# A change to a kernel

A Trainium2 kernel in Tile. Each change is traced through the code before it is run; then its result is given, and at the end why.

## The inputs

From the reference program:

~~~python
D_MODEL = 1024
BATCH = 1
SEQ = 512
DEPTH = 2
DEC_BATCH = 1
DEC_SEQ = 512
PAST_LEN = 128
RET_WIDTH = D_MODEL // 2
RET_HEADS = 4
RET_HEAD_DIM = RET_WIDTH // RET_HEADS
HY_WIDTH = D_MODEL // 4
POOL_WIDTH = D_MODEL // 4
POOL_GROUPS = 4
POOL_GROUP_DIM = POOL_WIDTH // POOL_GROUPS
POOL_WINDOWS = (2, 4, 8, 16)
IN_WIDTH = 4 * RET_WIDTH + 3 * HY_WIDTH + POOL_WIDTH
CHUNK = 128
ROPE_THETA = 10000.0
HY_ORDER = 2
HY_EMB_BANDS = 16
HY_EMB_DIM = 1 + 2 * HY_EMB_BANDS
HY_FILTER_HIDDEN = 64
HY_MIN_DECAY = math.log(1e-2) / 1.5
HY_MAX_DECAY = math.log(1e-2) / 0.3
D_FF = 2816
PLE_DIM = 256
EPS = 1e-6
kernel_name = "hybrid_retention_hyena_pool_encoder"
~~~

The reference program's inputs, by name, type and shape:

~~~text
x_prompt: float32 [1, 512, 1024]
x_sample: float32 [1, 512, 1024]
p_prompt: float32 [2, 1, 512, 256]
p_sample: float32 [2, 1, 512, 256]
norm_mix: float32 [2, 1024]
w_in: float32 [2, 1024, 3072]
ret_decay_fwd: float32 [2, 4]
ret_decay_bwd: float32 [2, 4]
ret_gn: float32 [2, 512]
hy_short_conv: float32 [2, 3, 768]
hy_w1: float32 [2, 33, 64]
hy_b1: float32 [2, 64]
hy_freq: float32 [2, 64]
hy_w2: float32 [2, 64, 64]
hy_b2: float32 [2, 64]
hy_w3: float32 [2, 64, 1024]
hy_bias: float32 [2, 2, 256]
pool_w: float32 [2, 4, 64, 64]
pool_scale: float32 [2, 256]
w_out: float32 [2, 1024, 1024]
norm_ffn: float32 [2, 1024]
ffn_w_up: float32 [2, 1024, 5632]
ffn_conv: float32 [2, 3, 2816]
ffn_w_down: float32 [2, 2816, 1024]
ple_w: float32 [2, 256, 1024]
ple_gate_w: float32 [2, 1024, 1024]
ple_norm: float32 [2, 1024]
norm_final: float32 [1024]
~~~

## The kernel

This version passes the check below. Parts that the changes do not touch are left out, as marked.

~~~python
from contextlib import ExitStack
import numpy as np
import concourse.bass as bass
import concourse.tile as tile
from concourse import mybir
from concourse._compat import with_exitstack
F32 = mybir.dt.float32
F16 = mybir.dt.float16
ACTF = mybir.ActivationFunctionType
ALU = mybir.AluOpType
PSUM = bass.MemoryType.PSUM
DRAM = bass.MemoryType.DRAM
T = 512
DM = 1024
NB = DM // 128
DEPTH = 2
HEADS = 4
DFF = 2816
NPAIR = DFF // 128
PARTS = [(0, 6), (6, 12), (12, 17), (17, 22)]
HYW = 256
EPS = 1e-6
WS = 64.0
QS = 8.0
PS = 8.0
VS = 4.0
MIXS = 16.0
FFS = 8.0
RS = 64.0
LAG = 5
PLAIN = 3
EARLY = "pl1"
LAT = {
    "cs": (0.9, 8.0),
    "h": (0.0, 8.0),
    "hb": (0.0, 13.0),
    "pool": (0.0, 11.0),
    "fold": (0.0, 6.0),
    "tok": (0.9, 4.0),
    "spec": (0, 10.0),
    "inv": (0, 8.0),
    "qk": (0.0, 5.0),
    "pt": (2.6, 8.0),
    "ov": (2.6, 3.0),
    "mixr": (0.0, 3.5),
    "x": (0, 3.0),
    "act": (0, 2.5),
    "xs": (0.0, 1.0),
    "e": (0.0, 3.0),
    "xf": (0.0, 4.0),
    "tot": (9.0, 9.0),
    "rec": (12.0, 20.0),
    "sin": (8.0, 11.0),
}
AHEAD = 21.0
WBUFS = 9
V_NMIX, V_NFFN, V_PLE, V_GN, V_HYC, V_FC, V_PSC, V_LGF, V_LGB, V_END = 0, 8, 16, 24, 28, 46, 112, 114, 118, 122
def tile_order():
    names = ["v00", "v01", "v10", "v11"]
    for h, more in enumerate((["hy0", "hy1", "hy2", "hy3"], ["hy4", "hy5", "pl0"], ["pl1"], [])):
        names += [f"q{h}", f"k{h}", f"g{h}"] + more
    names += [f"o{m}" for m in range(NB)]
    for j in range(PLAIN):
        names += [f"fg{j}", f"fu{j}"]
    tiles, steps = list(names), list(names)
    for j in range(PLAIN, NPAIR):
        tiles += [f"fg{j}", f"fu{j}"]
        seven = [f"f{j}.{q}" for q in range(7)]
        if j == PLAIN:
            steps += seven
        else:
            last = steps.pop(cut)
            steps[cut:cut] = [seven[0], last, seven[1], seven[2]]
            steps += seven[3:]
        cut = len(steps) - 1
        for t, (a, b) in enumerate(PARTS):
            if j == b - 1:
                ds = [f"d{t}_{m}" for m in range(NB)]
                tiles += ds
                steps += ds
    more = ["p0", "p1"] + [f"s{m}" for m in range(NB)]
    return tiles + more, steps + more
def step_time(name):
    if "." in name:
        return 2.58
    if name[0] == "d":
        a, b = PARTS[int(name[1])]
        return 1.29 * (b - a)
    return 10.3
TILES, STEPS = tile_order()
TILE_AT = {n: i for i, n in enumerate(TILES)}
STEP_AT = {n: i for i, n in enumerate(STEPS)}
NT, NS = len(TILES), len(STEPS)
class Trunk:
    def __init__(self, ctx, tc, io, dbg=None, depth=DEPTH):
        self.tc, self.nc, self.io, self.dbg, self.depth = tc, tc.nc, io, dbg or {}, depth
        pool = lambda name, bufs, **k: ctx.enter_context(tc.tile_pool(name=name, bufs=bufs, **k))
        self.cp = pool("const", 1)
        self.wr = pool("wraw", 4)
        self.wp = pool("wsplit", WBUFS)
        self.gp = pool("gen", 64)
        self.pp = pool("pad", 4)
        self.dp = pool("decay", 2)
        self.sp = pool("stat", 12)
        self.ps = pool("psum", 8, space=PSUM)
        self.dr = pool("dram", 1, space=DRAM)
        self.wt = {}
        self.plan_weights()
    def g(self, shape=(128, T), dt=F32, name="g"):
        return self.gp.tile(list(shape), dt, tag="g", name=name)
    def bank(self, shape=(128, T), dt=F32, name="ps"):
        return self.ps.tile(list(shape), dt, tag="ps", name=name)
    def act(self, out, in_, func=ACTF.Copy, **k):
        return self.nc.scalar.activation(out=out, in_=in_, func=func, **k)
    def stt(self, out, in0, scalar, in1, op0=ALU.mult, op1=ALU.add):
        return self.nc.vector.scalar_tensor_tensor(out=out, in0=in0, scalar=scalar, in1=in1, op0=op0, op1=op1)
    def tt(self, out, in0, in1, op, eng=None):
        return (eng or self.nc.vector).tensor_tensor(out=out, in0=in0, in1=in1, op=op)
    def ts(self, out, in0, s1, s2=None, op0=ALU.mult, op1=None, eng=None):
        k = {} if op1 is None else {"op1": op1}
        return (eng or self.nc.vector).tensor_scalar(out=out, in0=in0, scalar1=s1, scalar2=s2, op0=op0, **k)
    def load(self, out, in_):
        self.nc.sync.dma_start(out=out, in_=in_)
    def store(self, out, in_):
        self.nc.scalar.dma_start(out=out, in_=in_)
    def split(self, hi, lo, src, scale=1.0):
        self.act(hi, src, scale=scale)
        if isinstance(scale, float) and scale == 1.0:
            self.tt(lo, src, hi, ALU.subtract)
        else:
            self.stt(lo, src, scale, hi, ALU.mult, ALU.subtract)
    def dump(self, name, ap):
        if name in self.dbg:
            self.nc.sync.dma_start(out=self.dbg[name], in_=ap)
    def plan_weights(self):
        self.pieces, self.need, self.at = [], [], []
        clock, wants = 0.0, []
        for i in range(self.depth * NS):
            l, name = divmod(i, NS)
            name = STEPS[name]
            j, _, q = name.partition(".")
            if not q:
                self.pieces.append((self.piece_tile, l, name))
                wants.append(self.pieces[-1])
            else:
                if q == "0":
                    at = len(self.pieces) - (5 if self.pieces[-1][0] == self.piece_pair else 0)
                    self.pieces.insert(at, (self.piece_load, l, j))
                    self.pieces += [(self.piece_pair, l, j, k) for k in range(7)]
                wants.append((self.piece_pair, l, j, (0, 2, 3, 4, 5, 6, 6)[int(q)]))
            self.at.append(clock)
            clock += step_time(name)
        where = {p[1:]: k for k, p in enumerate(self.pieces)}
        for w in wants:
            self.need.append(max(self.need[-1:] + [where[w[1:]] + 1]))
        self.wnext = 0
        self.live = []
    def room(self):
        here = min(self.pos)
        self.live = [u for u in self.live if u >= here]
        return len(self.live) < WBUFS
    def prep(self, i):
        while self.wnext < self.need[i]:
            assert self.room()
            self.piece()
        k = i
        while k + 1 < len(self.at):
            frm = min(self.pos) if "." in STEPS[(k + 1) % NS] else i
            if self.at[k + 1] > self.at[frm] + AHEAD:
                break
            k += 1
        while self.wnext < self.need[k] and self.room():
            self.piece()
    def piece(self):
        p = self.pieces[self.wnext]
        p[0](*p[1:])
        self.wnext += 1
    def wtile(self, l, last):
        self.live.append(l * NS + STEP_AT[last])
        return self.wp.tile([128, 2, 1024], F16, tag="wspl", name="wspl")
    def raw(self, l, name):
        n = 1024
        if name[0] == "d":
            a, b = PARTS[int(name[1])]
            n = (b - a) * 128
        raw = self.wr.tile([128, 1024], F32, tag="wraw", name="wraw")
        self.load(raw[:, :n], self.io["w"][l * NT + TILE_AT[name]][:, :n])
        return raw, n
    def piece_tile(self, l, name):
        raw, n = self.raw(l, name)
        spl = self.wtile(l, name)
        self.split(spl[:, 0, :n], spl[:, 1, :n], raw[:, :n], WS)
        self.wt[l, name] = spl
    def piece_load(self, l, j):
        self.wt[l, j] = [self.raw(l, "fg" + j[1:])[0], self.raw(l, "fu" + j[1:])[0]]
    def piece_pair(self, l, j, k):
        g, u = self.wt[l, j]
        a11, a12, a21, a22 = g[:, 0:512], g[:, 512:1024], u[:, 0:512], u[:, 512:1024]
        if k in (0, 1, 3, 5):
            self.wt[l, j, k] = self.wtile(l, f"{j}.{(1, 6, 3, 5)[(0, 1, 3, 5).index(k)]}")
        t, half, q, src = ((0, 0, 0, a11), (1, 0, 6, a22), (0, 1, 1, a22), (3, 0, 2, a12), (3, 1, 3, a11),
                           (5, 0, 4, a12), (5, 1, 5, a21))[k]
        gq = self.nc.gpsimd
        if k == 2:
            self.tt(a22, a21, a22, ALU.add, gq)
            self.tt(a21, a11, a21, ALU.subtract, gq)
        elif k == 4:
            self.tt(a11, a22, a11, ALU.subtract, gq)
        elif k == 5:
            self.tt(a12, a12, a11, ALU.subtract, gq)
        w = self.wt[l, j, t][:, :, half * 512:half * 512 + 512]
        self.split(w[:, 0], w[:, 1], src, WS)
        self.wt[l, f"{j}.{q}"] = w
    def weight(self, l, name, *ss):
        i = l * NS + STEP_AT[name]
        for s in ss:
            self.pos[s] = i
        self.prep(i)
        return self.wt[l, name]
    def mm3(self, out, w, xs, n=8, order=None):
        order = list(order or range(n))
        wv = w[:, :, 0:n * 128].rearrange("p l (k f) -> p l k f", k=n)
        for i, kb in enumerate(order):
            first, last = i == 0, i == len(order) - 1
            x = xs[kb]
            self.nc.tensor.matmul(out, wv[:, 0, kb, :], x[:, 0], start=first, stop=False)
            self.nc.tensor.matmul(out, wv[:, 0, kb, :], x[:, 1], start=False, stop=False)
            self.nc.tensor.matmul(out, wv[:, 1, kb, :], x[:, 0], start=False, stop=last)
    def pass3(self, out, lh, ll, rh, rl, first, last):
        self.nc.tensor.matmul(out, lh, rh, start=first, stop=False)
        self.nc.tensor.matmul(out, lh, rl, start=False, stop=False)
        self.nc.tensor.matmul(out, ll, rh, start=False, stop=last)
    def rsqrt(self, src, n, scale):
        st = lambda nm: self.sp.tile([128, 16], F32, tag="st", name=nm)[:, :n]
        t, y = st("t"), st("y")
        self.ts(t, src, scale, EPS, ALU.mult, ALU.add)
        self.tt(y, t, self.mhalf[:, :n], ALU.pow, self.nc.gpsimd)
        return y
    def sumsq(self, acc, x, scale=1.0, eng=None):
        sq = self.g(name="sq")
        self.act(sq, x, ACTF.Square, scale=scale)
        if acc is None:
            return sq
        new = self.g(name="acc")
        self.tt(new, acc, sq, ALU.add, eng)
        return new
    def load_first(self):
        nc, cp, io = self.nc, self.cp, self.io
        self.ident = cp.tile([128, 128], F32, name="ident")
        self.ident16 = cp.tile([128, 128], F16, name="ident16")
        self.ones = cp.tile([128, 128], F32, name="ones")
        nc.vector.memset(self.ones, 1.0)
        self.ones16 = cp.tile([128, 128], F16, name="ones16")
        nc.vector.memset(self.ones16, 1.0 / RS)
        self.mhalf = cp.tile([128, 4], F32, name="mhalf")
        nc.vector.memset(self.mhalf, -0.5)
        self.load(self.ident, io["ident"])
        nc.vector.tensor_copy(self.ident16, self.ident)
        self.rope = cp.tile([128, 2, T], F32, name="rope")
    def consts(self):
        nc, cp, io = self.nc, self.cp, self.io
        self.vec, self.fcw, self.hcw, self.pscale, self.gns = [], [], [], [], []
        for l in range(self.depth):
            v = cp.tile([128, V_END], F32, name=f"vec{l}")
            self.load(v, io["vec"][l])
            f = cp.tile([128, 108], F32, name=f"scaled{l}")
            self.ts(f[:, 0:18], v[:, V_HYC:V_HYC + 18], 1.0 / WS)
            self.ts(f[:, 18:84], v[:, V_FC:V_FC + 66], 1.0 / WS)
            self.ts(f[:, 84:86], v[:, V_PSC:V_PSC + 2], MIXS)
            self.ts(f[:, 86:90], v[:, V_GN:V_GN + 4], MIXS / (PS * VS))
            self.vec.append(v)
            self.hcw.append(f[:, 0:18])
            self.fcw.append(f[:, 18:84])
            self.pscale.append(f[:, 84:86])
            self.gns.append(f[:, 86:90])
        self.nfin = cp.tile([128, NB], F32, name="nfin")
        self.load(self.nfin, io["nfin"])
        self.ddec = self.dr.tile([self.depth, HEADS, 128, 896], F32, name="ddec")
        self.ksp = self.dr.tile([9, 128, T], F32, name="ksp")
        self.xsp = self.dr.tile([2, NB, 128, T], F32, name="xsp")
    def log_sigmoid(self, out, x, n):
        st = lambda nm: self.sp.tile([128, 16], F32, tag="st", name=nm)[:, :n]
        ax, y, s, z, p = st("ax"), st("yy"), st("ss"), st("zz"), st("pp")
        self.ts(ax, x, -1.0)
        self.tt(ax, ax, x, ALU.min)
        self.act(y, ax, ACTF.Exp)
        self.ts(z, y, 2.0, None, ALU.add)
        self.nc.vector.reciprocal(out=z, in_=z)
        self.tt(s, y, z, ALU.mult)
        self.tt(z, s, s, ALU.mult)
        nc_ = [2.0 / (2 * k + 1) for k in range(9)]
        self.ts(p, z, nc_[8], nc_[7], ALU.mult, ALU.add)
        for k in range(6, -1, -1):
            self.tt(p, p, z, ALU.mult)
            self.ts(p, p, nc_[k], None, ALU.add)
        self.tt(p, p, s, ALU.mult)
        self.ts(ax, x, 0.0, None, ALU.min)
        self.tt(out, ax, p, ALU.subtract)
    def decay_thread(self, l, ev):
        nc, io = self.nc, self.io
        dpm = [[self.g(name="dpm")[:, 0:448] for _ in range(2)] for _ in range(2)]
        for c in range(2):
            for k in range(2):
                self.load(dpm[c][k], io["dpm"][:, k, c * 448:(c + 1) * 448])
        lg = self.cp.tile([128, 8], F32, name=f"lg{l}")
        self.log_sigmoid(lg, self.vec[l][:, V_LGF:V_LGF + 8], 8)
        yield 0.0, 4.0
        for h in range(HEADS):
# ... lines 309 to 315 left out
    def sine(self, a):
# ... lines 317 to 326 left out
        lim = 3.1415925
        self.ts(a, a, lim, -lim, ALU.min, ALU.max)
        self.act(a, a, ACTF.Sin)
    def filter_thread(self, l, ev):
        nc, io = self.nc, self.io
        ft = self.g(name="feats")
        self.load(ft[0:33, :], io["feats"])
        fw = self.g(name="fw")
        self.load(fw[0:64, 0:132], io["fw"][l])
        w3 = []
        for o in range(2):
            w = self.g(name="w3")
            self.load(w[0:64, :], io["w3"][l][:, o * T:(o + 1) * T])
            w3.append(w)
        bias = self.g(name="bias")
        self.load(bias, io["hbias"][l])
        w1, w2, b1, fr, b2 = fw[0:33, 0:64], fw[0:64, 64:128], fw[0:64, 128:129], fw[0:64, 129:130], fw[0:64, 130:131]
        yield 0.0, 0.0
        a = self.g(name="fa")
        p = self.bank(name="fp")
        nc.tensor.matmul(p[0:64, :], w1, ft[0:33, :], start=True, stop=True)
        self.ts(a[0:64, :], p[0:64, :], b1, fr, ALU.add, ALU.mult)
        self.sine(a[0:64, :])
        yield 0.9, LAT["sin"][l > 0]
        a2 = self.g(name="fa2")
        p = self.bank(name="fp")
        nc.tensor.matmul(p[0:64, :], w2, a[0:64, :], start=True, stop=True)
        self.ts(a2[0:64, :], p[0:64, :], b2, fr, ALU.add, ALU.mult)
        self.sine(a2[0:64, :])
        yield 0.9, LAT["sin"][l > 0]
        S = [self.g([128, 2, HYW], name=f"fs{j}") for j in range(4)]
        D = [self.g([128, 2, HYW], name=f"fd{j}") for j in range(4)]
        tot = self.g([128, 2, HYW], name="ftot")
        decs = []
        for j in range(2):
            dec = self.g(name="fdec")
            self.load(dec, io["fdecay"][:, 2 * j:2 * j + 2])
            decs.append(dec)
        for j in range(4):
            decb = decs[j // 2][:, (j % 2) * HYW:(j % 2 + 1) * HYW].rearrange("p (o c) -> p o c", o=1).to_broadcast([128, 2, HYW])
            for o in range(2):
                p = self.bank(name="fp")
                nc.tensor.matmul(p, a2[0:64, j * 128:(j + 1) * 128], w3[o][0:64, :], start=True, stop=True)
                hf = self.g([128, 2, HYW], name="hfb")
                self.tt(hf, p.rearrange("p (d c) -> p d c", d=2), decb, ALU.mult)
# ... lines 372 to 375 left out
                if j == 0:
                    self.tt(tot[:, o], ab[:, 0], ab[:, 1], ALU.add)
                else:
                    self.tt(tot[:, o], tot[:, o], ab[:, 0], ALU.add)
                    self.tt(tot[:, o], tot[:, o], ab[:, 1], ALU.add)
                self.tt(S[j][:, o], hf[:, 0], hf[:, 1], ALU.add)
                self.tt(D[j][:, o], hf[:, 0], hf[:, 1], ALU.subtract)
                yield 0.9, (3.0 if (j, o) != (3, 1) else LAT["tot"][l > 0])
        p = self.bank(name="fp")
        nc.tensor.matmul(p, self.ones, tot.rearrange("p o c -> p (o c)"), start=True, stop=True)
        rec = self.g(name="frec")
        nc.vector.reciprocal(out=rec, in_=p)
# ... lines 388 to 390 left out
        for k in range(2):
            for dst, X, op in ((sa, S, ALU.add), (sb, S, ALU.subtract), (da, D, ALU.add), (db, D, ALU.subtract)):
                t = self.g(name="fold")
                self.tt(t, fl(X[k]), fl(X[k + 2]), op, nc.gpsimd if k else None)
                dst.append(t)
        sa1 = self.g(name="fold1")
# ... lines 397 to 405 left out
        for i, (kind, pr, src) in enumerate(use):
            while len(mats) < min(i + 3, len(use)):
                m = self.g([128, 2, 128], name="fmat")
                self.load(m, io["fdft"][len(mats)])
# ... lines 410 to 429 left out
    def conv3(self, p, w, j, n):
        c = self.g(name="conv")
        self.act(c, p, ACTF.Copy, scale=w[:, n + j:n + j + 1])
        self.stt(c[:, 1:T], p[:, 0:T - 1], w[:, j:j + 1], c[:, 1:T])
        self.stt(c[:, 0:T - 1], p[:, 1:T], w[:, 2 * n + j:2 * n + j + 1], c[:, 0:T - 1])
        return c
    def fold(self, c):
        ab = self.g([128, 2, 256], name="ab")
        self.tt(ab[:, 0], c[:, 0:256], c[:, 511:255:-1], ALU.add)
        self.tt(ab[:, 1], c[:, 0:256], c[:, 511:255:-1], ALU.subtract)
        s = self.g([128, 2, 2, 256], F16, name="abs")
        self.split(s[:, 0], s[:, 1], ab)
        return s
# ... lines 443 to 515 left out
    def pooling(self, p, b, rc):
        nc = self.nc
        gq = nc.gpsimd
        pad = lambda nm: self.pp.tile([128, 528], F32, tag="pad", name=nm)
# ... lines 520 to 538 left out
    def rotate(self, p):
        sw = self.g(name="sw")
        self.act(sw[0:64, :], p[64:128, :])
        self.act(sw[64:128, :], p[0:64, :])
        t = self.g(name="rt")
        self.tt(t, p, self.rope[:, 0], ALU.mult)
        self.tt(sw, sw, self.rope[:, 1], ALU.mult, self.nc.gpsimd)
        self.tt(t, t, sw, ALU.add, self.nc.gpsimd)
        r = self.g([128, 2, T], F16, name="qk")
        self.split(r[:, 0], r[:, 1], t)
        return r
    def values(self, l, hf, h, s, tp, out):
# ... lines 551 to 559 left out
        mu = self.sp.tile([128, 16], F32, tag="st", name="mu")[:, 0:4]
# ... lines 561 to 567 left out
    def norm_steps(self, acc, scale, out):
# ... lines 569 to 573 left out
        rh = self.sp.tile([128, 16], F16, tag="st", name="rh")[:, 0:4]
        rl = self.sp.tile([128, 16], F32, tag="st", name="rl")[:, 0:4]
# ... lines 576 to 602 left out
    def pool_thread(self, l, b, m, u, pw, mix, ev):
        yield LAT["pool"]
        q = self.bank(name="pq")
        self.nc.tensor.matmul(q, pw, m, start=True, stop=True)
        out = self.g([128, 2, T], F16, name="mixp")
        self.split(out[:, 0], out[:, 1], q, self.pscale[l][:, b:b + 1])
        mix[6 + b] = out
        yield 0.86, 2.0
        ev.set()
    def hyena_thread(self, l, hy, evs, mix, ev):
# ... lines 613 to 640 left out
        ev.set()
    def head_thread(self, l, hd, qk, v, sg, dec, mix, ev):
        yield LAT["qk"]
        pt = []
# ... lines 645 to 673 left out
    def main_thread(self, s):
        nc, io = self.nc, self.io
# ... lines 676 to 687 left out
        for l in range(self.depth):
# ... lines 689 to 692 left out
            hw = self.hcw[l]
            mix = [None] * NB
            done = []
            hy, hev = [], [Event() for _ in range(6)]
            v = []
            for name in TILES[:TILE_AT["o0"]]:
                if name[0] == "v":
                    if name[2] == "0":
                        v.append([])
                        for tp in range(2):
                            self.values(l, int(name[1]), h, s, tp, v[-1])
                            yield 5.2, 0.0
                    continue
                if name == EARLY and s == 0 and l + 1 < self.depth:
                    self.spawn(self.filter_thread(l + 1, self.khat_ev[l + 1]))
                p = self._proj(l, name, h, s)
                if name[:2] == "hy":
                    if name == "hy0" and s == 0:
                        self.load_dft(l)
                    j = int(name[2])
                    hy.append(self.conv3(p, hw, j, 6))
                    yield 5.15, 0.0
# ... lines 715 to 718 left out
                elif name[:2] == "pl":
                    b = int(name[2])
                    if b == 0:
                        pw = self.g(name="poolw")
                        self.load(pw[:, 0:256], io["poolw"][l])
                    rc = self.g(name="rc")
                    self.load(rc, io["rcnt"][b])
                    m = self.pooling(p, b, rc)
                    yield 5.15, 0.0
# ... lines 728 to 735 left out
                else:
                    hd = int(name[1])
                    sg = self.g(name="sg")
                    self.act(sg, p, ACTF.Sigmoid, scale=1.0 / WS)
                    self.stt(sg, p, 1.0 / WS, sg, ALU.mult, ALU.mult)
                    dec = self.dp.tile([128, 896], F32, tag="dec", name="dec")
                    nc.sync.dma_start(out=dec, in_=self.ddec[l, hd])
                    yield 5.15, 0.0
                    done.append(Event())
                    self.spawn(self.head_thread(l, hd, qk, v, sg, dec, mix, done[-1]))
            h = None
            yield done
            src = io["x"] if l == 0 else self.xsp
            x = []
            acc = None
            for m in range(NB):
                t = self.g(name="x")
                self.load(t, src[s, m])
                p = self._proj(l, f"o{m}", mix, s)
                self.stt(t, p, 1.0 / (WS * MIXS), t)
                acc = self.sumsq(acc, t)
                x.append(t)
                me.urgent = m == 7
                yield 5.15, (0.0 if m < 7 else LAT["x"][1])
            mix = None
            h = []
            f = self.ffn[l]
            yield from self.h_steps(s, x, acc, vec[:, V_NFFN:V_NFFN + NB], h, f.hn[s])
            f.h[s], f.x[s] = h, x
            if s == 1:
                self.ffn_sums(f)
            for j in range(PLAIN):
                c = self.conv3(self._proj(l, f"fg{j}", h, s), self.fcw[l], j, NPAIR)
                self.act(c, c, ACTF.Gelu_apprx_tanh)
                yield 5.15, 0.0
                self.gated(f, s, c, self._proj(l, f"fu{j}", h, s))
                c = None
                yield 5.15, 0.0
            h = None
            if s == 0:
                yield [f.done]
            else:
                yield from self.ffn_joint(l, f)
                f.done.set(self.clock)
                yield 0.0, 0.0
            acts, t = f.acts[s], len(PARTS) - 1
            f.acts[s] = None
            pe = []
            for k in range(2):
                pin = self.g(name="pin")
                self.load(pin, io["p"][l, s, k])
                q = self.g([128, 2, T], F16, name="psp")
                self.split(q[:, 0], q[:, 1], pin)
                pe.append(q)
            for m in range(NB):
                self.down(l, t, m, s, acts, x)
                yield 0.645 * len(acts), 0.0
            acts = None
            xs = []
            for m in range(NB):
                t = self.g([128, 2, T], F16, name="xs")
                self.split(t[:, 0], t[:, 1], x[m])
# ... lines 798 to 800 left out
            acc = None
            for m in range(NB):
                w = self.weight(l, f"p{m // 4}", s)[:, :, (m % 4) * 256:(m % 4 + 1) * 256]
                p = self.bank(name="pe")
                self.mm3(p, w, pe, n=2)
                t = self.g(name="e")
                self.act(t, p, scale=1.0 / WS)
                acc = self.sumsq(acc, t)
                e.append(t)
                yield 1.3, 0.0
            ev = Event()
            self.spawn(self.ple_thread(e, acc, vec, ev))
            acc, late = None, []
            for m in range(NB):
                p = self._proj(l, f"s{m}", xs, s)
                sg = self.g(name="sg")
                self.act(sg, p, ACTF.Sigmoid, scale=1.0 / WS)
                late.append((m, sg))
                yield 5.15, 0.0
                if m == 0:
                    continue
                if m == 1:
                    yield [ev]
                for i, sg in late:
                    self.tt(sg, sg, e[i], ALU.mult, nc.gpsimd)
                    self.tt(x[i], x[i], sg, ALU.add)
                    acc = self.sumsq(acc, x[i])
                    if l + 1 < self.depth:
                        self.store(out=self.xsp[s, i], in_=x[i])
                late = []
            e = xs = None
            me.urgent = True
            yield LAT["xf"]
        out = []
        yield from self.norm_steps(acc, 1.0 / DM, out)
        for m in range(NB):
            t = self.g(name="out")
            self.stt(t, x[m], self.nfin[:, m:m + 1], out[0], ALU.mult, ALU.mult)
            nc.sync.dma_start(out=io["y"][s, m], in_=t)
    def gated(self, f, s, c, up):
        self.stt(c, up, FFS / WS, c, ALU.mult, ALU.mult)
        at = self.g([128, 2, T], F16, name="at")
        self.split(at[:, 0], at[:, 1], c)
        f.acts[s].append(at)
    def ffn_sums(self, f):
        (a, b), gq = f.hn, self.nc.gpsimd
        f.sums = [[], [], [], []]
        def part(i, t):
            o = self.g([128, 2, T], F16, name="hs")
            self.split(o[:, 0], o[:, 1], t)
            f.sums[i].append(o)
        for k in range(4):
            self.tt(a[k], b[k], a[k], ALU.subtract, gq if k % 2 else None)
            part(0, a[k])
        for k in range(4):
# ... lines 856 to 864 left out
    def down(self, l, t, m, s, acts, x):
        p = self._proj(l, f"d{t}_{m}", acts, s, n=len(acts))
        self.stt(x[m], p, 1.0 / (WS * FFS), x[m])
    def ffn_joint(self, l, f):
        nc, fcw = self.nc, self.fcw[l]
        b11, b21, b22 = f.h[0][0:4], f.h[0][4:8], f.h[1][4:8]
        t1, t2, t3, t4 = f.sums
# ... lines 872 to 874 left out
        first = STEP_AT[f"f{PLAIN}.0"]
        end = STEP_AT[f"d{len(PARTS) - 1}_0"]
        for name in STEPS[first:end]:
            if name[0] == "d":
                t, m = int(name[1]), int(name[3:])
                for s in range(2):
                    if m == 0:
                        f.down[s], f.acts[s] = f.acts[s], f.acts[s][PARTS[t][1] - PARTS[t][0]:]
                    self.weight(l, name, 0, 1)
                    self.down(l, t, m, s, f.down[s][:PARTS[t][1] - PARTS[t][0]], f.x[s])
                    if m == NB - 1:
                        f.down[s] = None
                yield 1.29 * (PARTS[t][1] - PARTS[t][0]), 0.0
                continue
            j, q = name[1:].split(".")
            j, q = int(j), int(q)
            w = self.weight(l, name, 0, 1)
            st = state.setdefault(j, {})
# ... lines 893 to 902 left out
            elif q == 2:
                self.tt(st["r1"], p, st["r1"], ALU.add)
                st["c0"] = self.conv3(st.pop("r1"), fcw, j, NPAIR)
                self.act(st["c0"], st["c0"], ACTF.Gelu_apprx_tanh)
                del st["Z"]
            elif q == 3:
                st["r2"] = self.g(name="r2")
                self.act(st["r2"], p)
            elif q == 4:
                self.tt(st["r2"], p, st["r2"], ALU.add)
                st["c1"] = self.conv3(st.pop("r2"), fcw, j, NPAIR)
                self.act(st["c1"], st["c1"], ACTF.Gelu_apprx_tanh)
                del st["Y"]
            elif q == 5:
                self.tt(st["r5"], p, st["r5"], ALU.add)
                self.gated(f, 1, st.pop("c1"), st.pop("r5"))
            else:
                self.gated(f, 0, st.pop("c0"), p)
                del state[j]
            st = p = None
            yield 2.58, 0.0
    def product(self, out, w, xs, first):
        for kb in range(4):
            wh, wl = (w[:, i, kb * 128:(kb + 1) * 128] for i in range(2))
            mm = lambda a, b, start=False, stop=False: self.nc.tensor.matmul(
                out, a, b, start=start, stop=stop, skip_group_check=not first)
            mm(wh, xs[kb][:, 0], start=first and kb == 0)
            mm(wh, xs[kb][:, 1])
            mm(wl, xs[kb][:, 0], stop=kb == 3)
    def ple_thread(self, e, acc, vec, ev):
        yield LAT["e"]
        out = []
        yield from self.norm_steps(acc, 1.0 / DM, out)
        for m in range(NB):
            self.stt(e[m], e[m], vec[:, V_PLE + m:V_PLE + m + 1], out[0], ALU.mult, ALU.mult)
        yield 0.0, 1.0
        ev.set()
    def spawn(self, gen):
        t = Thread(gen, len(self.threads))
        t.ready = self.clock
        self.threads.append(t)
        return t
    def schedule(self, mains):
        for t in mains:
            t.main = True
        while True:
            live = [t for t in self.threads if not t.over]
            if not live:
                return
            able = []
            for t in live:
                if t.wait is not None:
                    if any(e.time is None for e in t.wait):
                        continue
                    t.ready = max([t.ready] + [e.time for e in t.wait])
                    t.wait = None
                lag = LAG + 2 if STEPS[self.pos[0] % NS][0] == "f" else LAG
                if t is mains[0] and not mains[1].over and self.pos[0] - self.pos[1] >= lag:
                    continue
                able.append(t)
            now = [t for t in able if t.ready <= self.clock + 0.05]
            if not now:
                first = min(t.ready for t in able)
                now = [t for t in able if t.ready <= first + 0.05]
            now.sort(key=lambda t: (t.main and not t.urgent, t.at))
            t = now[0]
            self.clock = max(self.clock, t.ready)
            t.step(self)
    def _proj(self, l, nm, h, s, n=8):
        p = self.bank(name=nm)
        self.mm3(p, self.weight(l, nm, s), h, n=n)
        return p
    def run(self):
        self.threads = []
        self.clock = 0.0
        self.pos = [0, 0]
        self.khat_ev = [Event() for _ in range(self.depth)]
        self.ffn = [Ffn() for _ in range(self.depth)]
        a = self.spawn(self.main_thread(0))
        b = self.spawn(self.main_thread(1))
        self.load_first()
        a.step(self)
        a.step(self)
        self.consts()
        f = self.spawn(self.filter_thread(0, self.khat_ev[0]))
        f.step(self)
        f.ready = 18.0
        self.prep(0)
        b.step(self)
        b.ready = 24.0
        b.urgent = True
        self.load(self.rope, self.io["rope"])
        self.clock = 0.0
        for l in range(self.depth):
            self.spawn(self.decay_thread(l, None)).ready = 45.0 + 400.0 * l
        self.schedule([a, b])
class Ffn:
    def __init__(self):
        self.h, self.x, self.hn, self.sums = [None, None], [None, None], [[], []], None
        self.acts, self.down, self.done = [[], []], [None, None], Event()
class Event:
    def __init__(self):
        self.time = None
        self.owner = None
    def set(self, time=None):
        self.time = Thread.now if time is None else time
class Thread:
    now = 0.0
    def __init__(self, gen, at):
        self.gen, self.at, self.ready, self.wait, self.over, self.main = gen, at, 0.0, None, False, False
        self.urgent = False
    def step(self, k):
        Thread.now = max(self.ready, k.clock)
        try:
            r = next(self.gen)
        except StopIteration:
            self.over = True
            return
        if isinstance(r, list):
            self.wait = list(r)
        else:
            k.clock += r[0]
            self.ready = k.clock + r[1]
@with_exitstack
def trunk_kernel(ctx: ExitStack, tc: tile.TileContext, io, dbg=None, depth=DEPTH):
    k = Trunk(ctx, tc, io, dbg, depth)
    with tc.manual_schedule(engines={mybir.EngineType.PE, mybir.EngineType.SP}):
        k.run()
def _parts(a):
    hi = a.astype(np.float16)
    lo = (a - hi.astype(np.float64)).astype(np.float16)
    return hi, lo
def tables():
# ... lines 1036 to 1068 left out
    for par in range(2):
        for cs in range(2):
            f = np.concatenate(freq[par * 2:par * 2 + 2]).astype(np.float64)
            wgt = np.ones(256)
            if par == 0:
                wgt[0] = 0.5
                if cs == 1:
                    f[0] = 512.0
            fun = np.sin if cs else np.cos
            m = fun(2 * np.pi * f[None, :] * tau[:, None] / 1024)
            fm.append(np.stack(_parts(m), 0).reshape(2, 2, 128, 256).transpose(2, 1, 0, 3))
# ... lines 1080 to 1085 left out
    for kind, pr in (("r", 0), ("r", 1), ("n", 0), ("r", 2), ("r", 3), ("i", 0), ("i", 1), ("i", 2), ("i", 3)):
# ... lines 1087 to 1089 left out
        a = 2 * np.pi * ((f[None, :] * j) % 1024) / 1024
        m = np.sin(a) if kind == "i" else np.cos(a)
        if kind == "i" and pr >= 2:
            m[0] = np.sin(np.pi * (f % 4) / 2)
        mats.append(m.reshape(2, 128, 128).transpose(1, 0, 2))
    out["fdft"] = np.ascontiguousarray(np.stack(mats)).astype(f4)
    return out
def pack(inp, depth=DEPTH):
    a = {k: np.asarray(v) for k, v in inp.items()}
    f4 = np.float32
    out = tables()
    x = np.stack([a["x_prompt"][0], a["x_sample"][0]])
    out["x"] = np.ascontiguousarray(x.transpose(0, 2, 1).reshape(2, NB, 128, T))
    p = np.stack([a["p_prompt"][:, 0], a["p_sample"][:, 0]], 1)
    out["p"] = np.ascontiguousarray(p.transpose(0, 1, 3, 2).reshape(DEPTH, 2, 2, 128, T))
    w = np.zeros((depth, NT, 128, 1024), f4)
    def put(l, name, m):
        k = m.shape[0] // 128
        v = m.reshape(k, 128, m.shape[1]).transpose(1, 0, 2).reshape(128, -1)
        w[l, TILE_AT[name], :, :v.shape[1]] = v
    for l in range(depth):
        wi = a["w_in"][l]
        for j in range(6):
            put(l, f"hy{j}", wi[:, 2048 + j * 128:2176 + j * 128])
        for j in range(2):
# ... lines 1115 to 1117 left out
            for m in range(4):
                w[l, TILE_AT[f"p{j}"], :, m * 256:(m + 1) * 256] = (
                    a["ple_w"][l][:, (j * 4 + m) * 128:(j * 4 + m + 1) * 128].reshape(2, 128, 128).transpose(1, 0, 2).reshape(128, 256))
        for h in range(HEADS):
            put(l, f"q{h}", wi[:, h * 128:(h + 1) * 128])
            put(l, f"k{h}", wi[:, 512 + h * 128:640 + h * 128])
            put(l, f"g{h}", wi[:, 1536 + h * 128:1664 + h * 128])
        for m in range(NB):
            c = slice(m * 128, (m + 1) * 128)
            put(l, f"o{m}", a["w_out"][l][:, c])
            put(l, f"s{m}", a["ple_gate_w"][l][:, c])
            for t, (k0, k1) in enumerate(PARTS):
                put(l, f"d{t}_{m}", a["ffn_w_down"][l][k0 * 128:k1 * 128, c])
        for j in range(NPAIR):
            put(l, f"fg{j}", a["ffn_w_up"][l][:, j * 128:(j + 1) * 128])
            put(l, f"fu{j}", a["ffn_w_up"][l][:, DFF + j * 128:DFF + (j + 1) * 128])
    out["w"] = w.reshape(depth * NT, 128, 1024)
    col = lambda v: v.reshape(-1, 128).T
    vec = np.zeros((depth, 128, V_END), f4)
    fw = np.zeros((depth, 64, 132), f4)
    pw = np.zeros((depth, 128, 256), f4)
    for l in range(depth):
        vec[l, :, V_NMIX:V_NMIX + 8] = col(a["norm_mix"][l])
        vec[l, :, V_NFFN:V_NFFN + 8] = col(a["norm_ffn"][l])
        vec[l, :, V_PLE:V_PLE + 8] = col(a["ple_norm"][l])
        vec[l, :, V_GN:V_GN + 4] = col(a["ret_gn"][l])
        vec[l, :, V_HYC:V_HYC + 18] = col(a["hy_short_conv"][l])
        vec[l, :, V_FC:V_FC + 66] = col(a["ffn_conv"][l])
        vec[l, :, V_PSC:V_PSC + 2] = col(a["pool_scale"][l])
        vec[l, :, V_LGF:V_LGF + 4] = a["ret_decay_fwd"][l][None]
        vec[l, :, V_LGB:V_LGB + 4] = a["ret_decay_bwd"][l][None]
        fw[l, 0:33, 0:64] = a["hy_w1"][l]
        fw[l, :, 64:128] = a["hy_w2"][l]
        for k, n in enumerate(("hy_b1", "hy_freq", "hy_b2")):
            fw[l, :, 128 + k] = a[n][l]
        for g in range(4):
            c = (g // 2) * 128 + (g % 2) * 64
            pw[l, (g % 2) * 64:(g % 2) * 64 + 64, c:c + 64] = a["pool_w"][l, g]
    out["vec"], out["fw"], out["poolw"] = vec, fw, pw
    out["w3"] = np.ascontiguousarray(a["hy_w3"][:depth])
    out["hbias"] = np.ascontiguousarray(np.broadcast_to(a["hy_bias"][:depth].reshape(depth, 1, 512), (depth, 128, 512)))
    out["nfin"] = np.ascontiguousarray(col(a["norm_final"]))
    return out
def kernel(**inputs):
    import concourse.bacc as bacc
    from concourse.bass_utils import run_bass_kernel_spmd
    nc = bacc.Bacc("TRN2", target_bir_lowering=False, num_devices=1)
    arrays, io = {}, {}
    for name, v in pack(inputs).items():
        arrays[f"in_{name}"] = v
        io[name] = nc.dram_tensor(f"in_{name}", v.shape, mybir.dt.from_np(v.dtype), kind="ExternalInput").ap()
    io["y"] = nc.dram_tensor("out_y", (2, NB, 128, T), F32, kind="ExternalOutput").ap()
    with tile.TileContext(nc) as tc:
        trunk_kernel(tc, io)
    r = run_bass_kernel_spmd(nc, [arrays], core_ids=[0])
    y = r.results[0]["out_y"].reshape(2, DM, T).transpose(0, 2, 1)
    return np.ascontiguousarray(y[0:1]), np.ascontiguousarray(y[1:2])
~~~

## The check

Each version is built for the chip and then run in the instruction-level simulator with its race detector on. The run must end, and the outputs must be finite and agree with the reference within bounds. A version can fail by a data race, a semaphore race, a deadlock, NaN or inf, wrong values, a read of memory that it has not written, or a refusal by the build. The simulator fills memory that was never written with NaN and refuses most reads of bytes that still belong to an earlier tile. Tile gives a tile its slot at its first write; tiles of one tag take their slots in the order in which the code first writes them, while other ready work may be reordered; a deadlock over slots is found when the kernel is built.

## Change 1, to the kernel above

~~~diff
--- before.py
+++ after.py
@@ -54,6 +54,7 @@
 }
 AHEAD = 21.0
 WBUFS = 9
+RBUFS = 4
 V_NMIX, V_NFFN, V_PLE, V_GN, V_HYC, V_FC, V_PSC, V_LGF, V_LGB, V_END = 0, 8, 16, 24, 28, 46, 112, 114, 118, 122
 def tile_order():
     names = ["v00", "v01", "v10", "v11"]
@@ -96,7 +97,7 @@
         self.tc, self.nc, self.io, self.dbg, self.depth = tc, tc.nc, io, dbg or {}, depth
         pool = lambda name, bufs, **k: ctx.enter_context(tc.tile_pool(name=name, bufs=bufs, **k))
         self.cp = pool("const", 1)
-        self.wr = pool("wraw", 4)
+        self.wr = pool("wraw", RBUFS)
         self.wp = pool("wsplit", WBUFS)
         self.gp = pool("gen", 64)
         self.pp = pool("pad", 4)
@@ -133,19 +134,19 @@
         if name in self.dbg:
             self.nc.sync.dma_start(out=self.dbg[name], in_=ap)
     def plan_weights(self):
-        self.pieces, self.need, self.at = [], [], []
+        self.raws, self.pieces, self.need, self.at = [], [], [], []
         clock, wants = 0.0, []
         for i in range(self.depth * NS):
             l, name = divmod(i, NS)
             name = STEPS[name]
             j, _, q = name.partition(".")
             if not q:
+                self.raws.append((l, name))
                 self.pieces.append((self.piece_tile, l, name))
                 wants.append(self.pieces[-1])
             else:
                 if q == "0":
-                    at = len(self.pieces) - (5 if self.pieces[-1][0] == self.piece_pair else 0)
-                    self.pieces.insert(at, (self.piece_load, l, j))
+                    self.raws += [(l, "fg" + j[1:]), (l, "fu" + j[1:])]
                     self.pieces += [(self.piece_pair, l, j, k) for k in range(7)]
                 wants.append((self.piece_pair, l, j, (0, 2, 3, 4, 5, 6, 6)[int(q)]))
             self.at.append(clock)
@@ -153,8 +154,8 @@
         where = {p[1:]: k for k, p in enumerate(self.pieces)}
         for w in wants:
             self.need.append(max(self.need[-1:] + [where[w[1:]] + 1]))
-        self.wnext = 0
-        self.live = []
+        self.wnext = self.lnext = self.freed = 0
+        self.live, self.rawt = [], {}
     def room(self):
         here = min(self.pos)
         self.live = [u for u in self.live if u >= here]
@@ -175,26 +176,32 @@
         p = self.pieces[self.wnext]
         p[0](*p[1:])
         self.wnext += 1
+        self.load_raws()
     def wtile(self, l, last):
         self.live.append(l * NS + STEP_AT[last])
         return self.wp.tile([128, 2, 1024], F16, tag="wspl", name="wspl")
-    def raw(self, l, name):
-        n = 1024
-        if name[0] == "d":
-            a, b = PARTS[int(name[1])]
-            n = (b - a) * 128
-        raw = self.wr.tile([128, 1024], F32, tag="wraw", name="wraw")
-        self.load(raw[:, :n], self.io["w"][l * NT + TILE_AT[name]][:, :n])
-        return raw, n
+    def width(self, name):
+        if name[0] != "d":
+            return 1024
+        a, b = PARTS[int(name[1])]
+        return (b - a) * 128
+    def load_raws(self, ahead=RBUFS):
+        while self.lnext < min(self.freed + ahead, len(self.raws)):
+            l, name = self.raws[self.lnext]
+            n = self.width(name)
+            raw = self.wr.tile([128, 1024], F32, tag="wraw", name="wraw")
+            self.load(raw[:, :n], self.io["w"][l * NT + TILE_AT[name]][:, :n])
+            self.rawt[l, name] = raw
+            self.lnext += 1
     def piece_tile(self, l, name):
-        raw, n = self.raw(l, name)
+        n = self.width(name)
+        raw = self.rawt.pop((l, name))
         spl = self.wtile(l, name)
         self.split(spl[:, 0, :n], spl[:, 1, :n], raw[:, :n], WS)
         self.wt[l, name] = spl
-    def piece_load(self, l, j):
-        self.wt[l, j] = [self.raw(l, "fg" + j[1:])[0], self.raw(l, "fu" + j[1:])[0]]
+        self.freed += 1
     def piece_pair(self, l, j, k):
-        g, u = self.wt[l, j]
+        g, u = (self.rawt[l, n + j[1:]] for n in ("fg", "fu"))
         a11, a12, a21, a22 = g[:, 0:512], g[:, 512:1024], u[:, 0:512], u[:, 512:1024]
         if k in (0, 1, 3, 5):
             self.wt[l, j, k] = self.wtile(l, f"{j}.{(1, 6, 3, 5)[(0, 1, 3, 5).index(k)]}")
@@ -211,6 +218,9 @@
         w = self.wt[l, j, t][:, :, half * 512:half * 512 + 512]
         self.split(w[:, 0], w[:, 1], src, WS)
         self.wt[l, f"{j}.{q}"] = w
+        if k == 6:
+            self.freed += 2
+            del self.rawt[l, "fg" + j[1:]], self.rawt[l, "fu" + j[1:]]
     def weight(self, l, name, *ss):
         i = l * NS + STEP_AT[name]
         for s in ss:
@@ -256,23 +266,25 @@
         nc.vector.memset(self.mhalf, -0.5)
         self.load(self.ident, io["ident"])
         nc.vector.tensor_copy(self.ident16, self.ident)
+        self.vec = [cp.tile([128, V_END], F32, name=f"vec{l}") for l in range(self.depth)]
+        self.load(self.vec[0], io["vec"][0])
         self.rope = cp.tile([128, 2, T], F32, name="rope")
     def consts(self):
         nc, cp, io = self.nc, self.cp, self.io
-        self.vec, self.fcw, self.hcw, self.pscale, self.gns = [], [], [], [], []
+        self.fcw, self.hcw, self.pscale, self.gns = [], [], [], []
         for l in range(self.depth):
-            v = cp.tile([128, V_END], F32, name=f"vec{l}")
-            self.load(v, io["vec"][l])
+            v = self.vec[l]
             f = cp.tile([128, 108], F32, name=f"scaled{l}")
             self.ts(f[:, 0:18], v[:, V_HYC:V_HYC + 18], 1.0 / WS)
             self.ts(f[:, 18:84], v[:, V_FC:V_FC + 66], 1.0 / WS)
             self.ts(f[:, 84:86], v[:, V_PSC:V_PSC + 2], MIXS)
             self.ts(f[:, 86:90], v[:, V_GN:V_GN + 4], MIXS / (PS * VS))
-            self.vec.append(v)
             self.hcw.append(f[:, 0:18])
             self.fcw.append(f[:, 18:84])
             self.pscale.append(f[:, 84:86])
             self.gns.append(f[:, 86:90])
+        for l in range(1, self.depth):
+            self.load(self.vec[l], io["vec"][l])
         self.nfin = cp.tile([128, NB], F32, name="nfin")
         self.load(self.nfin, io["nfin"])
         self.ddec = self.dr.tile([self.depth, HEADS, 128, 896], F32, name="ddec")
@@ -822,7 +834,7 @@
                 if m == 1:
                     yield [ev]
                 for i, sg in late:
-                    self.tt(sg, sg, e[i], ALU.mult, nc.gpsimd)
+                    self.tt(sg, sg, e[i], ALU.mult, nc.gpsimd if i < NB - 1 else None)
                     self.tt(x[i], x[i], sg, ALU.add)
                     acc = self.sumsq(acc, x[i])
                     if l + 1 < self.depth:
@@ -983,12 +995,15 @@
         self.load_first()
         a.step(self)
         a.step(self)
-        self.consts()
+        self.load_raws(2)
         f = self.spawn(self.filter_thread(0, self.khat_ev[0]))
         f.step(self)
         f.ready = 18.0
-        self.prep(0)
+        self.load_raws()
         b.step(self)
+        self.consts()
+        for _ in range(2):
+            self.piece()
         b.ready = 24.0
         b.urgent = True
         self.load(self.rope, self.io["rope"])
~~~

### Trace

**Step 1. The hunks in order.**
- `RBUFS = 4`, with `pool("wraw", RBUFS)`: same slot count for tag `wraw`.
- `plan_weights`: a list `raws` of raw names is added, and the inserted `piece_load` entries go.
- Counters `lnext` and `freed`, and dict `rawt`.
- `piece` calls `load_raws` after each piece. `raw` becomes `width` plus `load_raws`.
- `piece_tile` pops its raw and adds 1 to `freed`. `piece_pair` reads `rawt`, and k == 6 adds 2.
- `load_first`: creates `vec0` and `vec1` ([128, 122] F32, pool `const`) and loads `vec[0]`.
- `consts`: the loop uses `self.vec[l]`. A second loop loads `vec[1]`.
- Main thread: the gate product for i == 7 moves from GpSimd to Vector.
- `run`: order becomes a, a, `load_raws(2)`, filter step, `load_raws()`, b, `consts`, two pieces.

**Step 2. Do raws and pieces keep one order?** Plain steps append one raw and one piece each, in the same iteration. At `q == "0"` two raws and seven pair pieces are appended together. For j = 6, the rule on `cut` puts f6.0 ahead of f5.6, and the `d0_*` steps come after f6.2. So raws run fg6, fu6, d0_0, ..., and pieces run the seven of f6, then d0_0. Removing `piece_load` also shifts no index that matters, since `where` is built afterwards from `pieces`. Consistent.

**Step 3. Is a raw present when its piece pops it?**
- First trips: `load_raws(2)` gives lnext = 2 (v00, v01). `load_raws()` gives lnext = 4 (v10, v11). Piece 0 pops v00, freed = 1, and the bound 5 loads one more. Piece 1 pops v01, freed = 2, lnext = 6.
- Middle trip, a pair with freed = F: raws F and F+1 are its own, lnext is F+4, and both are in `rawt`. Pieces k = 0..5 leave `freed` alone, so nothing is loaded. At k = 6 freed = F+2 and two loads follow, after the last `split` of that pair has been emitted.
- Last trip: `min(..., len(self.raws))` stops the loop.

At most four raw tiles are outstanding, equal to the slots.

**Step 4. Can the earlier loads close a cycle over slots?** SP is in the manually ordered set, so a load waiting for a `wraw` slot holds later SP loads. The slot's readers are splits, and the GpSimd `tt` calls for pairs, all emitted before that load, because `self.load_raws()` follows `p[0](*p[1:])`. Those splits need a `wspl` slot, freed by matmuls of steps below `min(self.pos)`, also already emitted. Their inputs come from earlier loads. Every wait points backwards in emission order, so no cycle follows. The two start pieces put two entries in `live`, below `WBUFS` = 9.

**Step 5. In-place pair updates.** `self.tt(a22, a21, a22, ALU.add, gq)` and its companions still act on the same halves of g and u, in the same k order. The lookup `self.rawt[l, n + j[1:]]` with j = "f3" gives "fg3" and "fu3", the keys appended to `raws`. The `del` comes after the last split. Closed.

**Step 6. The gate product.** For i == 7, `eng` is None, so `tt` picks `nc.vector`. The operands `sg` and `e[i]` are SBUF tiles at partition 0, F32. The following `self.tt(x[i], x[i], sg, ALU.add)` is a Vector read after a Vector write. The Trainium skill states that the pipeline drain does not make such a read safe without a semaphore; the dependency is on one tracked tile, `sg`, for which waits are generated as for any other. The operands start in one quadrant, so the two-input hang condition has no match.

**Step 7. `vec[0]`: who writes it before its reads?** `self.load(self.vec[0], io["vec"][0])` stands in `load_first`, which runs before `a.step`, b's step and `consts`. The early main-thread lines are left out, but whatever they read of layer 0 follows this load. `mhalf`, `ones16` and `ident` are also written in `load_first`. The filter's first step reads `io` only and writes its own tiles, so it does not need `consts`.

**Step 8. `vec[1]`: who writes it before its reads?** DEPTH is 2, so the loop in `consts` runs for l = 0 and l = 1.
- l = 0: `v = self.vec[0]`, loaded, and the four `ts` calls read real data.
- l = 1: `v = self.vec[1]`. The tile was created by the list comprehension in `load_first` and nothing has been written to it. The only loads of `vec` are the one for index 0 and the one in `for l in range(1, self.depth): self.load(self.vec[l], io["vec"][l])`, which stands after this loop.

Yet `self.ts(f[:, 0:18], v[:, V_HYC:V_HYC + 18], 1.0 / WS)` for l = 1 is emitted inside the loop, before that load, as are the calls for columns 18:84, 84:86 and 86:90.

**Step 9. Could tracking reverse that order?** Dependencies follow the order in which the code issues accesses. The read is first and the load second, so the pair is a write after read: the load is made to wait for the `ts` calls, not the other way round. No earlier tenant can supply the data either: pool `const` has its own slot for the named tile, and a tile gets its slot at its first write, which has not happened. The removed line `self.load(v, io["vec"][l])` carried the ordering that fed these reads.

**Step 10. What follows from it.** `scaled1` would hold values from unwritten bytes: `hcw[1]`, `fcw[1]`, `pscale[1]` and `gns[1]`, used by layer 1's convolutions, its pooling scale and, by name, its group norm. Any NaN there would come later than the faulty read itself.

**Step 11. Weighing.** The raw-tile counters, slot order and moved product close. The read of `vec1` before any write is certain on every schedule, because its load is ordered behind it. It is met near the start of the kernel, before any layer 1 output exists. The forecast is a read of memory that was never written; NaN in an output would be only its consequence, and a build-time complaint about the same read would be the nearest alternative.

Verdict before the run: it reads memory that it has not written, or goes out of bounds (chance of passing: 3 in 100).

### Result

The version read memory that it had not written, or went out of bounds.

~~~text
RuntimeError: Attempt to read data for sbuf tensor vec1_94 (id: 12) accessed memory that's uninitialized
~~~

## Trying a fix

Steps 8 and 9 found this fault: the message's `vec1_94` is `self.vec[1]`, read by the `ts` calls of the l = 1 trip in `consts` ahead of its load. The repair has to issue that load before the scaling loop; `load_first` keeps the early load of `vec[0]`.

~~~diff
--- before.py
+++ after.py
@@ -273,4 +273,6 @@
         nc, cp, io = self.nc, self.cp, self.io
         self.fcw, self.hcw, self.pscale, self.gns = [], [], [], []
+        for l in range(1, self.depth):
+            self.load(self.vec[l], io["vec"][l])
         for l in range(self.depth):
             v = self.vec[l]
@@ -284,6 +286,4 @@
             self.pscale.append(f[:, 84:86])
             self.gns.append(f[:, 86:90])
-        for l in range(1, self.depth):
-            self.load(self.vec[l], io["vec"][l])
         self.nfin = cp.tile([128, NB], F32, name="nfin")
         self.load(self.nfin, io["nfin"])
~~~

Every `vec` tile is now written before the first `ts` that reads it, and Tile makes those reads wait for the load. The count of tiles and loads is unchanged; the moved load goes into a `const` slot of its own and waits for no earlier tenant. What remains is a fault hidden so far, in the raw-tile counters or in b's step now standing before `consts`; the printed lines show none, so a pass is likely. Chance of passing: 88 in 100.

The patched version passed the check.

The run confirms that issuing the `vec[1]` load ahead of the scaling loop removes the refused read, and that no hidden fault then failed the check; the patched version was not run on a chip. The load need only have been issued before the `ts` calls of the l = 1 trip; ahead of the loop is one such place. The patch cures the fault and keeps the rest of the change, the early load of `vec[0]` included. The raw-tile counters, the new start order and the moved product passed together, so none was tested alone. What b's first step reads stands in left-out lines, so only the pass speaks for its place before `consts`.

## Why change 1 failed

The rule, from the check's description, is that a version can fail by a read of SBUF bytes that it has not written. Dependencies follow issue order, so a load issued after a read can only be made to wait for that read; it cannot feed it.

Before the change, `self.load(v, io["vec"][l])` stood ahead of the reads in the same iteration and protected both layers.

By the code a chip would be harmed too: `scaled1` would be computed from whatever bytes lay there. No chip run shows it.

The trace in hindsight. Step 8 decided it, by comparing the l = 1 reads with the place of the only load; step 9 correctly gave the direction of the dependency. Recounted: lnext goes 2, 4, 5, 6 with freed 0, 0, 1, 2, and raws and pieces keep one order. The part of step 7 on what the early main-thread steps read rested on left-out lines. The result settles that the build accepted the read and the simulator refused it, so the build complaint raised in step 11 did not occur. The patched version keeps the raw-tile counters and the moved product, so its pass supports steps 2 to 6 together, in the build and the simulator only.

To carry over. When a change moves the write that fills a tile, for example by splitting a loop that loaded and used each tile, check for every index that the write is issued before the first read, since Tile orders conflicting accesses as issued.
